# A change to a kernel

A Trainium2 kernel in raw Bass. Each change is traced through the code before it is run; then its result is given, and at the end why.

## The inputs

From the reference program:

~~~python
D_MODEL = 1024
BATCH = 1
SEQ = 1024
DEPTH = 1
DEC_BATCH = 8
DEC_SEQ = 4
PAST_LEN = 2048
PAGE_SIZE = 128
M_HEADS = 4
M_HEAD_DIM = D_MODEL // 8
D_A = M_HEADS * M_HEAD_DIM
CONV_W = 4
M_CHUNK = 128
N_HEADS = 8
HEAD_DIM = D_MODEL // 16
D_B = N_HEADS * HEAD_DIM
KV_GROUPS = 2
HEADS_PER_GROUP = N_HEADS // KV_GROUPS
KV_W = KV_GROUPS * HEAD_DIM
CMP_STRIDE = 16
CMP_BLOCK = 2 * CMP_STRIDE
SLC_BLOCK = 64
N_SELECT = 16
WINDOW = 512
Q_BLOCK = 128
D_FF = -(-8 * D_MODEL // (3 * 256)) * 256
RMS_EPS = 1e-6
NEG = -1e30
BIG = 1e30
SIZES = (2 * D_A, D_A, D_A, M_HEADS, M_HEADS, D_B, KV_W, KV_W, KV_W, KV_W, KV_W, KV_W, 3 * N_HEADS, 2 * D_MODEL)
SPLITS = tuple(int(s) for s in np.cumsum(SIZES)[:-1])
D_IN = sum(SIZES)
kernel_name = "hybrid_mlstm_nsa_decoder_step"
~~~

The reference program's inputs, by name, type and shape:

~~~text
x_prompt: float32 [1, 1024, 1024]
x_sample: float32 [8, 4, 1024]
cache_k_cmp: float32 [1, 160, 128, 2, 64]
cache_v_cmp: float32 [1, 160, 128, 2, 64]
cache_k_slc: float32 [1, 160, 128, 2, 64]
cache_v_slc: float32 [1, 160, 128, 2, 64]
state_k_win: float32 [1, 8, 512, 2, 64]
state_v_win: float32 [1, 8, 512, 2, 64]
state_conv: float32 [1, 8, 3, 1024]
state_C: float32 [1, 8, 4, 128, 128]
state_n: float32 [1, 8, 4, 128]
state_m: float32 [1, 8, 4]
page_table: int32 [8, 16]
norm_mix: float32 [1, 1024]
w_in: float32 [1, 1024, 5408]
b_in: float32 [1, 5408]
conv_w: float32 [1, 4, 1024]
conv_b: float32 [1, 1024]
cmp_pos_k: float32 [1, 32, 64]
cmp_pos_v: float32 [1, 32, 64]
cmp_proj_k: float32 [1, 64, 64]
cmp_proj_v: float32 [1, 64, 64]
m_norm: float32 [1, 512]
w_a: float32 [1, 512, 1024]
w_b: float32 [1, 512, 1024]
w_o: float32 [1, 1024, 1024]
norm_ffn: float32 [1, 1024]
w_ffn_in: float32 [1, 1024, 5632]
w_ffn_out: float32 [1, 2816, 1024]
norm_final: float32 [1024]
~~~

## The kernel

This version passes the check below. Parts that the changes do not touch are left out, as marked.

~~~python
import math
from contextlib import ExitStack
import numpy as np
import concourse.bass as bass
from concourse import mybir
F32 = mybir.dt.float32
I32 = mybir.dt.int32
F32R = mybir.dt.float32r
U32 = mybir.dt.uint32
ALU = mybir.AluOpType
ACT = mybir.ActivationFunctionType
AX = mybir.AxisListType
P = 128
DM = 1024
KD = DM // P
# ... lines 16 to 18 left out
TOK = SEQ + NS_TOK
QT = SEQ // P
TT = QT + 1
# ... lines 22 to 25 left out
NH, HD, NG = 8, 64, 2
HG = NH // NG
GD = NG * HD
STRIDE, CBLK = 16, 32
# ... lines 30 to 33 left out
DFF = 2816
FT = DFF // P
EPS = 1e-6
# ... lines 37 to 44 left out
R_VS, R_VW, R_END = 0, 128, 288
CH = TOK // 3
NCH = TOK // CH
FFN_RAW = 3
XT = CH // 4
TOKEN_CHUNKS = [(0, 512), (512, 512), (1024, NS_TOK)]
class Chain:
    def __init__(self, eng, sem, start=0):
        self.eng, self.sem, self.n = eng, sem, start
# ... lines 54 to 59 left out
        for bank, cols in pieces:
# ... lines 61 to 65 left out
    k.ident = k.sb("ident", [P, P])
# ... lines 67 to 76 left out
class Compress:
# ... lines 78 to 87 left out
        off = spare
# ... lines 89 to 101 left out
    def load_weights(self, sp):
        k = self.k
        for half in range(2):
            for kv, src in enumerate((k.cmp_pos_k, k.cmp_pos_v)):
                rows = src[0, half * STRIDE:(half + 1) * STRIDE].rearrange("j d -> (j d)").partition_broadcast(P)
                sp.dma_start(self.w_pos[2 * kv + half][:].rearrange("p j d -> p (j d)"), rows).then_inc(self.s_w, 16)
        sp.wait_ge(self.s_zero, 1)
        for kv, src in enumerate((k.cmp_proj_k, k.cmp_proj_v)):
            for g in range(NG):
                rows = slice(g * HD, (g + 1) * HD)
# ... lines 112 to 125 left out
    def load_prompt(self, pool, s_rows, n_rows):
# ... lines 127 to 129 left out
        for half in range(2):
            rows = k.cmp_pos_v[0, half * STRIDE:(half + 1) * STRIDE].rearrange("j d -> (j d)")
# ... lines 132 to 134 left out
        for kv, src in enumerate((k.o_k_cmp, k.o_v_cmp)):
# ... lines 136 to 161 left out
    def turn(self, pe, u):
# ... lines 163 to 165 left out
        sums, ident = self.half_sums[u % 2], self.k.ident
# ... lines 167 to 199 left out
class ChunkGates:
# ... lines 201 to 355 left out
    def turn_sample_columns(self, pe):
        pe.wait_ge(self.s_exp, 3)
        pe.wait_ge(self.s_cols_out, 1)
        pe.transpose(self.spread[0:NS_TOK, :], self.k.q_s[:], self.k.ident[:]).then_inc(self.s_cols, 1)
# ... lines 360 to 362 left out
        src = self.spread[0:NS_TOK, :].rearrange("p (q x) -> p q x", q=4)[:, :, 0:MH]
# ... lines 364 to 382 left out
def stage_project(k):
    nc, ps = k.nc, k.ps
    KB, NRAW, NSPLIT, LEAD = 4, 2, 3, 2
    PER = KD // KB
# ... lines 387 to 393 left out
    NTURN = JQ
    rows_of = ("kc", "vc", "ks", "kw", "vs", "vw")
    x_all = k.at("x_all", k.ROWS_OFF, [P, TT, DM])
    square = k.at("x_square", k.ROWS_OFF + TT * DM * 4, [P, DM])
    off = k.RING_OFF
# ... lines 399 to 410 left out
    off = k.AT_OFF + 2 * TOK * 4
# ... lines 412 to 428 left out
    s_const, s_ss, s_rstd, s_h = k.sem("constants"), k.sem("sum_squares"), k.sem("rstd_ready"), k.sem("h_ready")
    s_table, s_idx, s_iota, s_chain = k.sem("table_loaded"), k.sem("indices_ready"), k.sem("lanes"), k.sem("proj_chain")
    s_xt, s_xh, s_xl, s_xout = k.sem("norm_x_turned"), k.sem("hT_h_ready"), k.sem("hT_l_ready"), k.hT_stored
    s_raw = [k.sem(f"fm_raw_full{i}") for i in range(NRAW)]
    s_wh, s_wl, s_used = k.sem("fm_w_h"), k.sem("fm_w_l"), k.sem("fm_block_used")
# ... lines 434 to 469 left out
    with nc.Block() as block:
        @block.sync
        def _(sp):
# ... lines 473 to 476 left out
            def load(n):
                if n >= NRAW:
                    sp.wait_ge(s_wl, n - NRAW + 1)
                for cols, src in w_cols(n // PER, n % PER * KB):
                    sp.dma_start(raw[n % NRAW][:, :, cols], src).then_inc(s_raw[n % NRAW], 16)
            def store(j):
# ... lines 483 to 485 left out
                rows = staged[r][:] if r < 4 else k.rows[:, :, (R_VS, R_VW)[r - 4]:(R_VS, R_VW)[r - 4] + GD]
# ... lines 487 to 491 left out
                sp.dma_start(o_p[0, 0].rearrange("(t p) g d -> p t (g d)", p=P), rows[:, t0:QT, :]).then_inc(done, 16)
                if t0:
                    for b in range(NB):
                        dst = o_s[0, b, WIN - NT:].rearrange("t g d -> t (g d)")
                        sp.dma_start(dst, rows[NT * b:NT * (b + 1), QT, :]).then_inc(rest, 16)
                else:
                    sp.dma_start(o_s[0].rearrange("b t g d -> (b t) (g d)"), rows[0:NS_TOK, QT, :]).then_inc(rest, 16)
# ... lines 499 to 505 left out
            for n in range(NRAW, NBK):
                load(n)
                j, late = n // PER - 4, n % PER == 0
# ... lines 509 to 537 left out
        def _(pool):
            pool.memset(k.vector_rows[:], 0.0).then_inc(s_clear, 1)
            pool.memset(k.ones[:], 1.0).then_inc(s_const, 1)
            pool.memset(k.ident[:], 0.0).then_inc(s_const, 1)
# ... lines 542 to 567 left out
        def _(act):
            rows = k.vector_rows
# ... lines 570 to 581 left out
            ):
                act.dma_start(rows[first:first + n, :], src).then_inc(s_rows, 16)
            for col, a, b in ((0, C_I, C_F), (32, C_F, C_AQ), (64, C_G, C_MRG)):
                act.dma_start(rows[k.c_b_small:k.c_b_small + 1, col:col + b - a], k.b_in[0:1, a:b]).then_inc(s_rows, 16)
# ... lines 586 to 589 left out
            for tt in range(TT):
# ... lines 591 to 594 left out
                if tt:
                    act.wait_ge(s_ss, tt)
                act.activation(square[0:r, :], x_all[0:r, tt, :], ACT.Square,
                               accum_out=k.ss_x[0:r, tt:tt + 1]).then_inc(s_ss, 1)
            act.wait_ge(s_rstd, 1)
            act.activation(k.rstd_x[:], k.rstd_x[:], ACT.Sqrt).then_inc(s_rstd, 1)
            def split(n):
                if n >= NBK:
                    return
                act.wait_ge(s_raw[n % NRAW], full_at[n])
                if n >= NSPLIT:
                    act.wait_ge(s_used, n - NSPLIT + 1)
                act.copy(w_h[n % NSPLIT][:], raw[n % NRAW][:]).then_inc(s_wh, 1)
# ... lines 608 to 616 left out
            def evac(j):
                kind, i = feats[j]
                act.wait_ge(s_used, PER * (j + 1))
# ... lines 620 to 677 left out
            for n in range(NBK + 4):
# ... lines 679 to 682 left out
                turned = 1 <= j <= NTURN
# ... lines 684 to 701 left out
        def _(dve):
# ... lines 703 to 712 left out
            dve.wait_ge(s_ss, TT)
            dve.tensor_scalar(k.rstd_x[:], k.ss_x[:], 1.0 / DM, EPS, ALU.mult, ALU.add).then_inc(s_rstd, 1)
            dve.wait_ge(s_rstd, 2)
            dve.reciprocal(k.rstd_x[:], k.rstd_x[:]).then_inc(s_rstd, 1)
# ... lines 717 to 783 left out
        def _(pe):
# ... lines 785 to 787 left out
            pe.transpose(ps[:, 6, 0:k.NCOL], k.vector_rows[:], k.ident[0:k.NCOL, 0:k.NCOL]).then_inc(s_rows_t, 1)
# ... lines 789 to 811 left out
            def turn_tail(i):
# ... lines 813 to 819 left out
                pe.transpose(ps[:, 6, P:P + NB * (CW - 1)], past_rows[:, i * P:(i + 1) * P],
                             k.ident[0:NB * (CW - 1), 0:NB * (CW - 1)]).then_inc(s_tail, 1)
            for n in range(NBK):
# ... lines 823 to 829 left out
                for kt in range(KB):
# ... lines 831 to 834 left out
                    if kt == KB - 1:
                        mm.then_inc(s_used, 1)
# ... lines 837 to 857 left out
def stage_mlstm(k):
    nc, ps = k.nc, k.ps
    V1 = MD + 1
    off = k.SPARE_OFF
# ... lines 862 to 869 left out
    weight = work("mlstm_E", [P, MH, P])
# ... lines 871 to 873 left out
    off = k.WORK_OFF
# ... lines 875 to 912 left out
    s_hn, s_hnt, s_at, s_out, s_chain = (k.sem("hn_ready"), k.sem("hn_turned"), k.sem("aT_ready"),
# ... lines 914 to 917 left out
    S = QT
    BACK = S // 2 + 1
# ... lines 920 to 928 left out
    with nc.Block() as block:
        @block.sync
        def _(sp):
# ... lines 932 to 936 left out
            sp.dma_start(k.o_C[1][0].rearrange("b h k v -> k (b h) v"), C_s[:, :, 0:MD]).then_inc(s_out, 16)
# ... lines 938 to 1000 left out
        def _(pe):
            pe.wait_ge(n_n, 16)
            pe.transpose(ps[:, DC, 0:NB * MH], n_in[:], k.ident[0:NB * MH, 0:NB * MH]).then_inc(s_nt, 1)
# ... lines 1004 to 1037 left out
            for c in range(S + 1):
# ... lines 1039 to 1072 left out
                else:
                    for b in range(NB):
                        if b <= BACK - 1:
                            late = S - BACK + 1 + b
                            if b:
                                pe.wait_ge(s_at, late)
# ... lines 1079 to 1089 left out
            pe.transpose(ps[0:NB * MH + MH, KT, 0:P], n_cols[:], k.ident[:]).then_inc(s_nt, 1)
        @block.scalar
        def _(act):
# ... lines 1093 to 1113 left out
            def root(lot):
                c0, c1, n = lots[lot]
                act.wait_ge(s_var, lot + 1)
                act.activation(tmp[0:n, c0:c1, :], tmp[0:n, c0:c1, :], ACT.Sqrt).then_inc(s_root, 1)
# ... lines 1118 to 1128 left out
            for c in range(S):
# ... lines 1130 to 1134 left out
                if c < 3 * NG:
# ... lines 1136 to 1138 left out
                    act.copy(h, src).then_inc(s_keys_h, 1)
# ... lines 1140 to 1149 left out
            act.dma_start(k.o_n[1][0].rearrange("b h k -> (b h) k"), n_rows[0:NB * MH, :]).then_inc(s_out, 16)
            act.dma_start(k.o_n[0][0, 0], n_rows[NB * MH:, :]).then_inc(s_out, 16)
        @block.vector
        def _(dve):
# ... lines 1154 to 1219 left out
            def scale_and_shift(lot):
# ... lines 1221 to 1227 left out
                dve.tensor_scalar(v, v, EPS, None, ALU.add).then_inc(s_var, 1)
# ... lines 1229 to 1269 left out
def stage_nsa_prompt(k):
    nc, ps = k.nc, k.ps
# ... lines 1272 to 1276 left out
    off = k.CMP_END
# ... lines 1278 to 1289 left out
    off = k.ATTN_OFF
# ... lines 1291 to 1330 left out
    s_turn, s_pv, s_out = k.sem("probs_turned"), k.sem("pv_product"), k.sem("nsa_out")
# ... lines 1332 to 1341 left out
    with nc.Block() as block:
# ... lines 1343 to 1378 left out
        def _(pe):
# ... lines 1380 to 1407 left out
            def turn(x):
# ... lines 1409 to 1420 left out
                mm.then_inc(s_turn, 1)
            def pv(x):
                b, n, (branch, kt, _, m) = tiles[x]
                g, _ = batches[b]
                if n == 0 and b:
                    pe.wait_ge(s_out, b)
# ... lines 1427 to 1448 left out
        def _(act):
            def exp_slc(u):
# ... lines 1451 to 1454 left out
                act.activation(s[:, 0:keys], s[:, 0:keys], ACT.Exp, bias=top[:, u % NS, 0:1], scale=-1.0,
                               accum_out=sums[b % 2][:, i:i + 1]).then_inc(s_ea, 1)
            def exp_win_cmp(u):
# ... lines 1458 to 1460 left out
                for br, (a, m) in ((WINB, (SEQ, min(batches[b][1] + 1, WT) * P)), (CMP, (SEQ + LW, NCB))):
                    ins = act.activation(s[:, a:a + m], s[:, a:a + m], ACT.Exp, bias=top[:, u % NS, br:br + 1], scale=-1.0,
                                         accum_out=sums[b % 2][:, br * HG + i:br * HG + i + 1])
                ins.then_inc(s_eb, 1)
            def high_part(x):
                b, n, (_, _, _, m) = tiles[x]
                act.wait_ge(s_turn, x + 1)
                if x >= NPT:
                    act.wait_ge(s_pv, x - NPT + 1)
                act.copy(pt_h[x % NPT][0:m, :], ps[0:m, 4 + x % NTB, :]).then_inc(s_ph, 1)
            def out_part(b):
                g, _ = batches[b]
                act.wait_ge(s_pv, first_tile[b + 1])
                if b:
                    act.wait_ge(s_out, b)
                act.copy(part[own_rows(g), :], ps[other_rows(g), 7, :]).then_inc(s_part, 1)
            for n in range(3 * NG):
                src, h, _ = value_parts(n)
                act.copy(h, src).then_inc(s_vh, 1)
# ... lines 1480 to 1491 left out
        def _(dve):
            link = Chain(dve, s_chain)
            def room(u):
                b = u // HG
                if b >= 2:
                    dve.wait_ge(s_turn, first_tile[b - 1])
# ... lines 1498 to 1547 left out
            def out_sum(b):
# ... lines 1549 to 1551 left out
                dve.tensor_tensor(k.bT[own, :, qt * P:(qt + 1) * P], ps[own, 7, :].rearrange("p (i q) -> p i q", i=HG),
                                  part[own, :].rearrange("p (i q) -> p i q", i=HG), ALU.add).then_inc(s_out, 1)
# ... lines 1554 to 1574 left out
def stage_nsa_samples(k):
    nc, ps = k.nc, k.ps
    HALF = NB // 2
    R = NH * NT
# ... lines 1579 to 1585 left out
    off = k.KT_OFF
# ... lines 1587 to 1596 left out
    before = k.at("block_before", off, [P, NBLK, NBLK])
    off += NBLK * NBLK * 4
    assert off <= k.CMP_OFF
    off = k.QK_OFF
    score = k.at("sample_scores", off, [P, CMP + P])
    off += (CMP + P) * 4
    NX = 4
# ... lines 1604 to 1641 left out
    s_x = [k.sem(f"sample_rows_loaded{i}") for i in range(NX)]
    s_xw = [k.sem(f"window_rows_loaded{i}") for i in range(2)]
    s_turn, s_scores, s_cmp_scores = k.sem("s_k_turned"), k.sem("s_scores_done"), k.sem("s_cmp_scores")
# ... lines 1645 to 1647 left out
    s_p, s_pv, s_out, s_slc_used = k.sem("s_probs_ready"), k.sem("s_pv_product"), k.sem("s_out_evac"), k.sem("s_x_used")
# ... lines 1649 to 1659 left out
    with nc.Block() as block:
# ... lines 1661 to 1675 left out
        def _(pool):
            link = Chain(pool, s_chain_p)
            def gather(n):
                h, kv, b = loads[n]
                if n >= NX:
                    pool.wait_ge(s_slc_used, n - NX + 1)
                cache = (k.cache_k_slc, k.cache_v_slc)[kv]
                pool.indirect_dma_start(
# ... lines 1684 to 1686 left out
                    .then_inc(s_x[n % NX], 16)
# ... lines 1688 to 1719 left out
        def _(pe):
            lot = [0]
            def turn(tiles):
# ... lines 1723 to 1727 left out
                mm.then_inc(s_turn, 1)
# ... lines 1729 to 1733 left out
            for h in range(2):
                for b in range(HALF):
                    bb = HALF * h + b
                    rows = slice(R * b, R * (b + 1))
                    n = 2 * HALF * h + b
                    if b == 0 and h:
                        pe.wait_ge(s_out, h)
# ... lines 1741 to 1748 left out
                    if b == 2:
# ... lines 1750 to 1752 left out
                        pe.matmul(ps[:, 6 + x_ % 2, 0:NBLK], same[:], part[:], start=True, stop=True).then_inc(s_turn, 1)
                        lot[0] += 1
                    pe.wait_ge(s_x[n % NX], 16 * (n // NX + 1))
# ... lines 1756 to 1776 left out
                for b in range(HALF):
# ... lines 1778 to 1780 left out
                    pe.wait_ge(s_x[n % NX], 16 * (n // NX + 1))
# ... lines 1782 to 1795 left out
                pe.transpose(ps[:, 4, 0:P], o_rows[:], k.ident[:]).then_inc(s_ot, 1)
        def evacuate(eng, copy, which, h, n):
# ... lines 1798 to 1800 left out
            eng.wait_ge(s_turn, x_ + 1)
            src = ps[:, 6 + x_ % 2, :]
            if n == IMP:
                if h:
                    eng.wait_ge(s_ranked, h)
                copy(imp[:], src[:, 0:NBLK]).then_inc(s_ev[which], 1)
                return
            n -= n > IMP
            if n < HALF * KLOTS:
# ... lines 1810 to 1814 left out
                copy(dst, src).then_inc(s_ev[which], 1)
# ... lines 1816 to 1819 left out
            if a + 4 <= STRIDE + WA:
                copy(pt[:, a:a + 4, :].rearrange("p c q -> p (c q)"), src).then_inc(s_ev[which], 1)
# ... lines 1822 to 1826 left out
        def _(act):
            for h in range(2):
                act.wait_ge(s_neg, 2 * h + 1)
                act.activation(score[:, CMP:CMP + NC], score[:, CMP:CMP + NC], ACT.Exp, bias=neg_tops[:, 2:3],
                               accum_out=sums[:, 2:3]).then_inc(s_exp, 1)
# ... lines 1832 to 1836 left out
                act.activation(score[:, WINC:WNEW + NS_TOK], score[:, WINC:WNEW + NS_TOK], ACT.Exp,
                               bias=neg_tops[:, 1:2], accum_out=sums[:, 1:2]).then_inc(s_exp, 1)
# ... lines 1839 to 1841 left out
        def _(dve):
            link = Chain(dve, s_chain)
            dve.wait_ge(s_iota, 6)
            for g in range(NG):
                rows = slice(g * HD, (g + 1) * HD)
# ... lines 1847 to 1876 left out
            for h in range(2):
# ... lines 1878 to 1887 left out
                link(dve.reciprocal(factor[:, 2:3], sums[:, 2:3]))
# ... lines 1889 to 1929 left out
                link(dve.reciprocal(factor[:, 0:2], sums[:, 0:2]))
# ... lines 1931 to 1939 left out
                for g in range(NG):
                    rows = slice(g * HD, (g + 1) * HD)
                    src = ps[rows, 4, 0:R * HALF].rearrange("p (b g i t) -> p b g i t", b=HALF, g=NG, i=HG)[:, :, g]
                    t0 = SEQ + h * HALF * NT
                    dst = k.bT[rows, :, t0:t0 + HALF * NT].rearrange("p i (b t) -> p b i t", b=HALF)
                    ins = dve.tensor_copy(dst, src)
                ins.then_inc(s_out, 1)
def stage_merge(k):
    nc, ps = k.nc, k.ps
    KB = 4
    NRAW, NSPLIT, LEAD = 5, 3, 2
    act_bytes = HG * TOK * 4
    raw = [k.at(f"merge_raw{i}", k.ROWS_OFF + i * KB * 512, [P, KB, P]) for i in range(NRAW)]
    free = k.ROWS_OFF + NRAW * KB * 512
    b_l, b_h = k.at("bT_l", k.VA_OFF, [P, HG, TOK], F32R), k.at("bT_h", free, [P, HG, TOK], F32R)
    assert free + act_bytes <= k.VA_OFF
    a_l, a_h = k.at("aT_l", k.AT_OFF, [P, MH, TOK], F32R), k.at("aT_h", k.VA_OFF + act_bytes, [P, MH, TOK], F32R)
    assert k.VA_OFF + 2 * act_bytes <= k.AT_OFF
    off = k.QK_OFF
# ... lines 1959 to 1966 left out
    assert off <= k.TOP
    off = k.SPARE2_OFF
    sig = [k.at(f"merge_sigmoid{i}", off + i * TOK * 4, [P, NCH, CH]) for i in range(2)]
    tmp = k.at("merge_product", off + 2 * TOK * 4, [P, NCH, CH])
    assert off + 3 * TOK * 4 <= k.HT_OFF
    k.ffn_raw = [k.at(f"ffn_raw{i}", k.ROWS_OFF + i * KD * 512, [P, KD, P]) for i in range(FFN_RAW)]
    k.s_ffn_raw = [k.sem(f"ffn_raw_full{i}") for i in range(FFN_RAW)]
    off = k.ROWS_OFF + FFN_RAW * KD * 512
    x_rows = k.at("x_rows", off, [P, TT, DM])
    off += TT * DM * 4
    ss = k.at("x1_square_sums", off, [P, TOK])
    square = [k.at(f"x1_square{i}", off + (1 + i) * TOK * 4, [P, TOK]) for i in range(2)]
    assert off + 3 * TOK * 4 <= k.QK_OFF
# ... lines 1980 to 1989 left out
    n_dma, full_at = [0] * NRAW, []
    for n, (src, _, _) in enumerate(blocks):
        n_dma[n % NRAW] += NG if src == "b" else 1
        full_at.append(16 * n_dma[n % NRAW])
    s_raw = [k.sem(f"merge_raw_full{i}") for i in range(NRAW)]
    s_h, s_l, s_used = k.sem("w_h_ready"), k.sem("w_l_ready"), k.sem("w_block_used")
    s_xh, s_xl = k.sem("operand_h_ready"), k.sem("operand_l_ready")
    s_hx = [k.sem(f"hT_h_loaded{i}") for i in range(KD // 2)]
    s_sig, s_mul, s_y = k.sem("merge_sigmoids"), k.sem("merge_products"), k.sem("y_ready")
    s_x = [k.sem(f"x_cols_loaded{i}") for i in range(XG)]
    s_xt, s_xt_copied, s_x1 = k.sem("x_turned"), k.sem("xT_copied"), k.sem("x1_ready")
    s_sq, s_ss, s_tot, s_rs = k.sem("x1_squared"), k.sem("x1_summed"), k.sem("x1_totals"), k.sem("x1_roots")
# ... lines 2002 to 2009 left out
    with nc.Block() as block:
        @block.sync
        def _(sp):
# ... lines 2013 to 2015 left out
            for n, (src, kt, f) in enumerate(blocks):
# ... lines 2017 to 2019 left out
                if n >= NRAW:
                    sp.wait_ge(s_l, n - NRAW + 1)
                slot, full = raw[n % NRAW], s_raw[n % NRAW]
# ... lines 2023 to 2026 left out
                elif src == "a":
                    sp.dma_start(slot[:], w_a[:, :, cols]).then_inc(full, 16)
                elif src == "o":
                    sp.dma_start(slot[:], w_o[:, kt:kt + KB, cols]).then_inc(full, 16)
                else:
                    c = C_MRG + (src == "gate_b") * DM + f * P
# ... lines 2033 to 2039 left out
        def _(pool):
            for f in range(KD):
                pool.wait_ge(s_mul, 2 * (f + 1))
                pool.tensor_tensor(y[:, f, :], y[:, f, :], flat(tmp), ALU.add).then_inc(s_y, 1)
            pool.wait_ge(s_used, NM)
            xp = k.x_prompt[0].rearrange("(t p) d -> p t d", p=P)
            for i in range(XG):
                cols = slice(i * DM // XG, (i + 1) * DM // XG)
# ... lines 2048 to 2050 left out
            for f in range(1, KD):
                pool.wait_ge(s_sq, f + 1)
                if f > 1:
                    pool.wait_ge(s_ss, f - 1)
                pool.tensor_tensor(ss[:], ss[:], square[f % 2][:], ALU.add).then_inc(s_ss, 1)
        @block.scalar
        def _(act):
            def split(n):
                if n >= NBK:
                    return
                act.wait_ge(s_raw[n % NRAW], full_at[n])
                if n >= NSPLIT:
                    act.wait_ge(s_used, n - NSPLIT + 1)
                act.copy(w_h[n % NSPLIT][:], raw[n % NRAW][:]).then_inc(s_h, 1)
            for n in range(LEAD):
                split(n)
            for kd in range(MH):
                act.copy(a_h[:, kd, :], k.aT[:, kd, :]).then_inc(s_xh, 1)
            for n, (src, _, f) in enumerate(blocks[:NM]):
                split(n + LEAD)
                if n == 0:
                    for kd in range(HG):
                        act.copy(b_h[:, kd, :], k.bT[:, kd, :]).then_inc(s_xh, 1)
                if src.startswith("gate") and ends[n]:
                    part = int(src == "gate_b")
                    act.wait_ge(s_used, n + 1)
                    if f:
                        act.wait_ge(s_mul, 2 * f - 1 + part)
# ... lines 2079 to 2081 left out
            act.wait_ge(s_used, LAST_GATE)
            for kd in range(KD):
                act.wait_ge(s_y, kd + 1)
                act.copy(y_h[:, kd, :], y[:, kd, :]).then_inc(s_xh, 1)
            def square_tile(f):
                act.wait_ge(s_x1, f + 1)
                if f >= 3:
                    act.wait_ge(s_ss, f - 2)
                act.activation(square[f % 2][:] if f else ss[:], k.x1[:, f, :], ACT.Square).then_inc(s_sq, 1)
            for f in range(KD):
                for j, (a, m) in enumerate(TOKEN_CHUNKS):
                    act.wait_ge(s_xt, 3 * f + j + 1)
                    act.copy(k.x1[:, f, a:a + m], ps[:, 6 + (3 * f + j) % 2, 0:m]).then_inc(s_xt_copied, 1)
# ... lines 2095 to 2099 left out
            for c in range(NCH):
                act.wait_ge(s_ms, c + 1)
                act.activation(k.rs[:, chunk(c)], k.rs[:, chunk(c)], ACT.Sqrt).then_inc(s_rs, 1)
        @block.vector
        def _(dve):
            def split(n):
# ... lines 2106 to 2108 left out
                dve.tensor_tensor(w_l[n % NSPLIT][:], raw[n % NRAW][:], w_h[n % NSPLIT][:].bitcast(F32), ALU.subtract)\
# ... lines 2110 to 2117 left out
            for n, (src, _, f) in enumerate(blocks[:NM]):
# ... lines 2119 to 2122 left out
                if src in "ab":
                    part = int(src == "b")
                    dve.wait_ge(s_sig, 2 * f + part + 1)
                    dve.wait_ge(s_used, n + 1)
                    if part == 0:
                        dst = y[:, f, :].rearrange("p (c n) -> p c n", c=NCH)
                    else:
                        if f:
                            dve.wait_ge(s_y, f)
                        dst = tmp[:]
                    dve.tensor_tensor(dst, sig[part][:], banks(product[n]), ALU.mult).then_inc(s_mul, 1)
            for kd in range(KD):
                split_operand(y, y_h, y_l, kd, MH + HG + kd)
            for f in range(KD):
# ... lines 2137 to 2139 left out
                dve.wait_ge(s_used, n + 2)
                dve.wait_ge(s_xt_copied, 3 * (f + 1))
                x1 = k.x1[:, f, :].rearrange("p (c n) -> p c n", c=NCH)
                dve.tensor_tensor(x1, x1, banks(product[n]), ALU.add).then_inc(s_x1, 1)
            for c in range(NCH):
                dve.wait_ge(s_tot, c + 1)
                dve.tensor_scalar(k.rs[:, chunk(c)], ps[:, c, 0:CH], 1.0 / DM, EPS, ALU.mult, ALU.add).then_inc(s_ms, 1)
            for c in range(NCH):
                dve.wait_ge(s_rs, c + 1)
                dve.reciprocal(k.rs[:, chunk(c)], k.rs[:, chunk(c)])
        @block.tensor
        def _(pe):
# ... lines 2152 to 2154 left out
            for n, (src, kt0, f) in enumerate(blocks):
                p = product[n]
                if kt0 == 0:
                    if src.startswith("gate") and p:
                        pe.wait_ge(s_sig, 2 * f + int(src == "gate_b"))
                    elif src in "ab" and p > 1:
                        pe.wait_ge(s_mul, 2 * f + int(src == "b"))
                    elif src == "o" and f < 2:
                        pe.wait_ge(s_sig, 2 * KD)
                        pe.wait_ge(s_mul, 2 * KD)
                    elif src == "o":
# ... lines 2166 to 2168 left out
                for kt in range(KB):
                    if f == 0 and src.startswith("gate"):
                        pe.wait_ge(s_hx[(kt0 + kt) // 2], 16)
                    elif f == 0:
# ... lines 2173 to 2175 left out
                mm.then_inc(s_used, 1)
                if src == "o" and kt0 == 0:
                    if f % (KD // XG) == 0:
                        pe.wait_ge(s_x[f // (KD // XG)], 32)
                    for j, (a, m) in enumerate(TOKEN_CHUNKS):
                        if 3 * f + j >= 2:
                            pe.wait_ge(s_xt_copied, 3 * f + j - 1)
                        for t in range(0, m, P):
                            r = min(P, m - t)
                            mm = pe.transpose(ps[:, 6 + (3 * f + j) % 2, t:t + r],
                                              x_rows[0:r, (a + t) // P, f * P:(f + 1) * P], k.ident[0:r, 0:r])
                        mm.then_inc(s_xt, 1)
            pe.wait_ge(s_x1, KD)
            pe.wait_ge(s_ss, KD - 1)
            for c in range(NCH):
                pe.matmul(ps[:, c, 0:CH], k.ones[:], ss[:, chunk(c)], start=True, stop=True).then_inc(s_tot, 1)
def stage_ffn(k):
    nc, ps = k.nc, k.ps
    HT = TOK // 2
    HC = HT // 2
    KB = KD
    NRAW, NSPLIT, LEAD = FFN_RAW, 3, 2
    raw, s_raw = k.ffn_raw, k.s_ffn_raw
# ... lines 2199 to 2204 stand in the diff
    w_l = [k.at(f"ffn_w_l{i}", off + (2 * i + 1) * KB * 512, [P, KB, P], F32R) for i in range(NSPLIT)]
    off += 2 * NSPLIT * KB * 512
    assert off <= k.TOP
    off = k.SPARE2_OFF + TOK * 4
    gu = [k.at(f"ffn_act{i}", off + i * HT * 4, [P, HT]) for i in range(2)]
# ... lines 2210 to 2216 stand in the diff
    NGU = len(half)
    for f in range(KD):
        half += [("down", kt, min(KB, FT - kt), f) for kt in range(0, FT, KB)]
    NH_ = len(half)
    blocks = [(hf,) + b for hf in range(2) for b in half]
    NBK = len(blocks)
    s_h, s_l, s_used = k.sem("ffn_w_h_ready"), k.sem("ffn_w_l_ready"), k.sem("ffn_block_used")
    s_t2, s_h2h, s_h2, s_h2b = (k.sem("h2_tile_ready"), k.sem("h2_h_ready"), k.sem("h2_ready_first_half"),
# ... lines 2225 to 2230 stand in the diff
        return t.rearrange("p (c n) -> p c n", c=2)
    def down_bank(f):
        return 2 * (f % 4)
    with nc.Block() as block:
        @block.sync
        def _(sp):
            w_gu = k.w_ffn_in[0].rearrange("(k p) n -> p k n", p=P)
            w_down = k.w_ffn_out[0].rearrange("(k p) n -> p k n", p=P)
# ... lines 2239 to 2244 stand in the diff
                else:
                    c = (src == "up") * DFF + f * P
                    w = w_gu[:, :, c:c + P]
                sp.dma_start(raw[n % NRAW][:, 0:m, :], w).then_inc(s_raw[n % NRAW], 16)
        @block.gpsimd
        def _(pool):
            for hf in range(2):
                for kd in range(KD if hf else 0):
                    u = KD * hf + kd
# ... lines 2254 to 2256 left out
                for f in range(FT):
                    u = FT * hf + f
# ... lines 2259 to 2262 left out
        def _(act):
            def split(n):
# ... lines 2265 to 2267 left out
                act.wait_ge(s_raw[n % NRAW], 16 * (n // NRAW + 1))
                if n >= NSPLIT:
                    act.wait_ge(s_used, n - NSPLIT + 1)
                act.copy(w_h[n % NSPLIT][:, 0:m, :], raw[n % NRAW][:, 0:m, :]).then_inc(s_h, 1)
            def h2_tile(u):
                act.wait_ge(s_t2, u + 1)
                act.copy(h2_h[:, u % KD, :], h2[u % 2][:]).then_inc(s_h2h, 1)
            def act_high(u):
                act.wait_ge(s_mul, u + 1)
                act.copy(act_h[:, u % FT, :], gu[u % 2][:]).then_inc(s_ah, 1)
            for n in range(LEAD):
                split(n)
            for kd in range(KD):
                h2_tile(kd)
# ... lines 2282 to 2287 stand in the diff
                    act.wait_ge(s_used, n + 1)
# ... lines 2289 to 2294 stand in the diff
                    if hf == 0:
                        h2_tile(KD + f)
        @block.vector
        def _(dve):
            def split(n):
                if n >= NBK:
                    return
                m = blocks[n][3]
                dve.wait_ge(s_h, n + 1)
                dve.tensor_tensor(w_l[n % NSPLIT][:, 0:m, :], raw[n % NRAW][:, 0:m, :],
                                  w_h[n % NSPLIT][:, 0:m, :].bitcast(F32), ALU.subtract).then_inc(s_l, 1)
            def h2_tile(hf, kd):
                u = KD * hf + kd
                if 2 <= u < KD + 2:
                    dve.wait_ge(s_h2, u - 1)
                elif u >= 2:
                    dve.wait_ge(s_h2b, u - KD - 1)
                tokens = slice(hf * HT, (hf + 1) * HT)
                dve.scalar_tensor_tensor(h2[u % 2][:], k.x1[:, kd, tokens],
# ... lines 2314 to 2320 left out
                    h2_tile(0, kd + 1)
                dve.wait_ge(s_h2h, kd + 1)
                dve.tensor_tensor(h2_l[:, kd, :], h2[kd % 2][:], h2_h[:, kd, :].bitcast(F32), ALU.subtract)\
                   .then_inc(s_h2, 1)
            for n, (hf, src, kt, m, f) in enumerate(blocks):
                split(n + LEAD)
                u = FT * hf + f
                if src == "up":
                    dve.wait_ge(s_silu, u + 1)
# ... lines 2330 to 2335 stand in the diff
                        h2_tile(1, f)
                    if kt + m == FT:
                        dve.wait_ge(s_used, n + 1)
                        x1 = two(k.x1[:, f, hf * HT:(hf + 1) * HT])
                        dve.tensor_tensor(x1, x1, pair(down_bank(f)), ALU.add).then_inc(s_x2, 1)
        @block.tensor
        def _(pe):
            for n, (hf, src, kt0, m, f) in enumerate(blocks):
                u = FT * hf + f
                pe.wait_ge(s_l, n + 1)
                if src == "down":
                    if kt0 == 0:
                        if f < 4:
                            pe.wait_ge(s_mul, FT * (hf + 1) - (1 if f < 2 else 0))
                        else:
                            pe.wait_ge(s_x2, KD * hf + f - 3)
                    if f == 0:
                        pe.wait_ge(s_al, FT * hf + kt0 + m)
                    first_bank = down_bank(f)
                    x_h, x_l = act_h, act_l
                else:
                    if src == "gate" and f >= 2:
                        pe.wait_ge(s_mul, u - 1)
                    elif src == "gate" and hf:
# ... lines 2360 to 2365 stand in the diff
                        pe.wait_ge(s_h2b if hf else s_h2, kt + 1)
                    last = kt0 + kt == (FT if src == "down" else KD) - 1
# ... lines 2368 to 2376 stand in the diff
    square = k.at("final_square", off, [P, DM])
    off += DM * 4
    y = [k.at(f"final_rows{i}", off + i * DM * 4, [P, DM]) for i in range(3)]
    off += 3 * DM * 4
    ss = k.at("final_square_sums", off, [P, NX])
    rs = k.at("final_rstd", off + 64, [P, NX])
    s_w, s_turn, s_ss, s_rs, s_y = (k.sem("final_weight_loaded"), k.sem("final_turned"), k.sem("final_ss"),
                                    k.sem("final_rstd_ready"), k.sem("final_ready"))
    s_out = k.y_stored
    with nc.Block() as block:
        @block.sync
# ... lines 2388 to 2395 stand in the diff
                n_out[t % 3] += 16
                if m < XT:
                    sp.dma_start(k.y_sample.rearrange("b t d -> (b t) d"), y[t % 3][m:XT, :]).then_inc(s_out[t % 3], 16)
# ... lines 2399 to 2409 stand in the diff
                mm.then_inc(s_turn, 1)
# ... lines 2411 to 2440 stand in the diff
    BASE = 16512
    def __init__(self, nc, ctx):
        self.nc, self.ctx, self.low, self.stage_sems = nc, ctx, 0, []
    def at(self, name, offset, shape, dtype=F32):
        return self.nc.alloc_sbuf_tensor_at(name, shape, dtype, offset=self.BASE + offset)
    def sb(self, name, shape, dtype=F32):
        t = self.at(name, self.low, shape, dtype)
        size = 4
        for n in shape[1:]:
            size *= n
        self.low += (size + 31) // 32 * 32
        assert self.low <= self.HT_OFF
        return t
    def sem(self, name):
        s = self.nc.alloc_semaphore(name)
        self.stage_sems.append(s)
        return s
# ... lines 2458 to 2461 left out
    HT_OFF = 15104
    ROWS_OFF = HT_OFF + KD * TOK * 4
# ... lines 2464 to 2477 left out
def build(nc, ins, outs):
    with ExitStack() as ctx:
        k = Kit(nc, ctx)
        (k.x_prompt, k.x_sample, k.cache_k_cmp, k.cache_v_cmp, k.cache_k_slc, k.cache_v_slc, k.state_k_win,
         k.state_v_win, k.state_conv, k.state_C, k.state_n, k.state_m, k.page_table, k.norm_mix, k.w_in, k.b_in,
         k.conv_w, k.conv_b, k.cmp_pos_k, k.cmp_pos_v, k.cmp_proj_k, k.cmp_proj_v, k.m_norm, k.w_a, k.w_b, k.w_o,
         k.norm_ffn, k.w_ffn_in, k.w_ffn_out, k.norm_final) = ins
        k.y_prompt, k.y_sample = outs[0:2]
        (k.o_k_cmp, k.o_v_cmp, k.o_k_slc, k.o_v_slc, k.o_k_win, k.o_v_win, k.o_conv, k.o_C, k.o_n, k.o_m) = [
            tuple(outs[2 + 2 * n:4 + 2 * n]) for n in range(10)]
        k.ps = ctx.enter_context(nc.psum_tensor("banks", [P, 8, 512], F32))
# ... lines 2489 to 2494 stand in the diff
        k.decay = k.sb("decay", [P, MH, QT + NB])
        k.neg_m, k.q_p = k.sb("neg_m", [MH * QT, P]), k.sb("gates_by_chunk", [P, P])
        k.neg_m_s, k.q_s = k.sb("neg_m_samples", [MH, NS_TOK]), k.sb("gates_samples", [P, NS_TOK])
        k.kc_p, k.vc_p = k.sb("kcT_prompt", [P, HD]), k.sb("vc_prompt", [P, GD])
        k.gates, k.page_idx = k.sb("branch_gates", [P, TT, NH, 3]), k.sb("page_idx", [P, NB], I32)
        k.n_rows = k.sb("n_rows", [NB * MH + MH, P])
        k.SPARE_OFF = k.low
        k.hT_l = k.at("hT_l", k.HT_OFF, [P, KD, TOK], F32R)
        k.hT_copy = nc.dram_tensor("hT_copy", [2, P, KD, TOK], F32, kind="Internal").ap()
        k.rows = k.at("token_rows", k.ROWS_OFF, [P, TT, R_END])
# ... lines 2505 to 2513 left out
        k.x1 = k.at("x1T", k.HT_OFF, [P, KD, TOK])
# ... lines 2515 to 2520 left out
_INS = ["x_prompt", "x_sample", "cache_k_cmp", "cache_v_cmp", "cache_k_slc", "cache_v_slc", "state_k_win",
        "state_v_win", "state_conv", "state_C", "state_n", "state_m", "page_table", "norm_mix", "w_in", "b_in",
        "conv_w", "conv_b", "cmp_pos_k", "cmp_pos_v", "cmp_proj_k", "cmp_proj_v", "m_norm", "w_a", "w_b", "w_o",
        "norm_ffn", "w_ffn_in", "w_ffn_out", "norm_final"]
_OUTS = [(1, SEQ, DM), (NB, NT, DM)]
# ... lines 2526 to 2531 left out
def kernel(**inputs):
# ... lines 2533 to 2542 left out
    for i, shape in enumerate(_OUTS):
# ... lines 2544 to 2547 left out
~~~

## The check

Each version is built for the chip and then run in the instruction-level simulator with its race detector on. The run must end, and the outputs must be finite and agree with the reference within bounds. A version can fail by a data race, a semaphore race, a deadlock, NaN or inf, wrong values, a read of memory that it has not written, or a refusal by the build. The simulator fills memory that was never written with NaN and refuses most reads of bytes that still belong to an earlier tile.

## Change 1, to the kernel above

~~~diff
--- before.py
+++ after.py
@@ -2199,6 +2199,7 @@
     off = k.ROWS_OFF + NRAW * KB * 512
     h2_h, h2_l = (k.at(f"h2_{s}", off + i * KD * HT * 4, [P, KD, HT], F32R) for i, s in enumerate("hl"))
     off += 2 * KD * HT * 4
+    act_off = off
     act_h, act_l = (k.at(f"act_{s}", off + i * FT * HT * 4, [P, FT, HT], F32R) for i, s in enumerate("hl"))
     off += 2 * FT * HT * 4
     w_h = [k.at(f"ffn_w_h{i}", off + 2 * i * KB * 512, [P, KB, P], F32R) for i in range(NSPLIT)]
@@ -2210,7 +2211,8 @@
     off += 2 * HT * 4
     h2 = [k.at(f"h2_tile{i}", off + i * HT * 4, [P, HT]) for i in range(2)]
     off += 2 * HT * 4
-    assert off <= k.HT_OFF
+    k.early_ss, k.early_rs = k.at("early_square_sums", off, [P, 8]), k.at("early_rstd", off + 32, [P, 8])
+    assert off + 64 <= k.HT_OFF
     half = []
     for f in range(FT):
         half += [("gate", 0, KD, f), ("up", 0, KD, f)]
@@ -2225,6 +2227,23 @@
                                 k.sem("h2_ready_second_half"))
     s_silu, s_mul, s_ah, s_al, s_x2 = (k.sem("silu_done"), k.sem("act_multiplied"), k.sem("act_h_ready"),
                                        k.sem("act_l_ready"), k.sem("x2_ready"))
+    EARLY = HT // XT
+    late = [act_off + (i * FT + FT - 4) * HT * 4 for i in range(2)]
+    e_rows = [k.at(f"early_rows{i}", late[i], [P, DM]) for i in range(2)]
+    e_weight, e_square = (k.at(f"early_{name}", late[i] + 2 * HT * 4, [P, DM]) for i, name in enumerate(("weight", "square")))
+    assert DM * 4 <= 2 * HT * 4
+    e_ss, e_rs = k.early_ss, k.early_rs
+    s_ew, s_et, s_ec, s_ess, s_ems, s_ert, s_ers, s_ey = (
+        k.sem("early_weight_loaded"), k.sem("early_rows_turned"), k.sem("early_rows_copied"), k.sem("early_squared"), k.sem("early_mean_square"),
+        k.sem("early_root"), k.sem("early_rstd"), k.sem("early_rows_ready"))
+    def early_tile(hf, src, f, at):
+        t = (f - at) // 2
+        return t if hf and src in ("gate", "up") and f >= at and (f - at) % 2 == 0 and t < EARLY else None
+    def turned(t):
+        bank = 4 * (t0_f(t) % 2) + 2
+        return ps[0:XT, bank:bank + 2, :]
+    def t0_f(t):
+        return 2 * t
     def pair(bank):
         return ps[:, bank:bank + 2, 0:HC]
     def two(t):
@@ -2239,6 +2258,9 @@
             for n, (hf, src, kt, m, f) in enumerate(blocks):
                 if n < NRAW:
                     continue
+                if n == NH_ + NRAW + 2:
+                    sp.wait_ge(s_used, NH_)
+                    sp.dma_start(e_weight[:], k.norm_final.partition_broadcast(P)).then_inc(s_ew, 16)
                 sp.wait_ge(s_l, n - NRAW + 1)
                 if src == "down":
                     w = w_down[:, kt:kt + m, f * P:(f + 1) * P]
@@ -2282,6 +2304,19 @@
             for n, (hf, src, kt, m, f) in enumerate(blocks):
                 split(n + LEAD)
                 u = FT * hf + f
+                t = early_tile(hf, src, f, 4)
+                if t is not None and src == "gate":
+                    act.wait_ge(s_ey, t + 1)
+                    act.dma_start(k.y_prompt[0, t * XT:(t + 1) * XT], e_rows[t % 2][0:XT]).then_inc(k.y_early[t % 2], 16)
+                t = early_tile(hf, src, f, 2)
+                if t is not None and src == "gate":
+                    act.wait_ge(s_et, t + 1)
+                    if t >= 2:
+                        act.wait_ge(k.y_early[t % 2], 16 * (t // 2))
+                    act.copy(e_rows[t % 2][0:XT].rearrange("p (a n) -> p a n", a=2), turned(t)).then_inc(s_ec, 1)
+                if hf and src == "gate" and f == FT - 5:
+                    for i in range(2):
+                        act.wait_ge(k.y_early[i], 16 * EARLY // 2)
                 if src == "gate":
                     if f:
                         act_high(u - 1)
@@ -2289,6 +2324,16 @@
                     if u >= 2:
                         act.wait_ge(s_al, u - 1)
                     act.activation(two(gu[u % 2][:]), pair(4 * (f % 2)), ACT.Silu).then_inc(s_silu, 1)
+                    t = early_tile(hf, src, f, 2)
+                    if t is not None:
+                        act.wait_ge(s_ec, t + 1)
+                        act.activation(e_square[0:XT], e_rows[t % 2][0:XT], ACT.Square,
+                                       accum_out=e_ss[0:XT, t:t + 1]).then_inc(s_ess, 1)
+                elif src == "up":
+                    t = early_tile(hf, src, f, 2)
+                    if t is not None:
+                        act.wait_ge(s_ems, t + 1)
+                        act.activation(e_rs[0:XT, t:t + 1], e_rs[0:XT, t:t + 1], ACT.Sqrt).then_inc(s_ert, 1)
                 elif src == "down" and kt == 0:
                     if f == 0:
                         act_high(FT * hf + FT - 1)
@@ -2330,6 +2375,21 @@
                     dve.wait_ge(s_used, n + 1)
                     dve.tensor_tensor(two(gu[u % 2][:]), two(gu[u % 2][:]), pair(4 * (f % 2) + 2), ALU.mult)\
                        .then_inc(s_mul, 1)
+                    t = early_tile(hf, src, f, 2)
+                    if t is not None:
+                        rstd = e_rs[0:XT, t:t + 1]
+                        dve.wait_ge(s_ert, t + 1)
+                        dve.reciprocal(rstd, rstd).then_inc(s_ers, 1)
+                        dve.wait_ge(s_ers, t + 1)
+                        if t == 0:
+                            dve.wait_ge(s_ew, 16)
+                        rows = e_rows[t % 2][0:XT]
+                        dve.scalar_tensor_tensor(rows, rows, rstd, e_weight[0:XT], ALU.mult, ALU.mult).then_inc(s_ey, 1)
+                elif early_tile(hf, src, f, 2) is not None:
+                    t = early_tile(hf, src, f, 2)
+                    dve.wait_ge(s_ess, t + 1)
+                    dve.tensor_scalar(e_rs[0:XT, t:t + 1], e_ss[0:XT, t:t + 1], 1.0 / DM, EPS, ALU.mult, ALU.add)\
+                       .then_inc(s_ems, 1)
                 elif src == "down":
                     if kt == 0 and hf == 0:
                         dve.wait_ge(s_used, NGU)
@@ -2360,6 +2420,9 @@
                         pe.wait_ge(s_x2, KD - 2 + 2 * f)
                     first_bank = 4 * (f % 2) + 2 * int(src == "up")
                     x_h, x_l = h2_h, h2_l
+                t = early_tile(hf, src, f, 2)
+                if t is not None and src == "up":
+                    pe.wait_ge(s_ec, t + 1)
                 pieces = [(first_bank + c, slice(c * HC, (c + 1) * HC)) for c in range(2)]
                 for kt in range(m):
                     if src == "gate" and f == 0:
@@ -2368,9 +2431,16 @@
                     mm = split_product(pe, ps, w_h[n % NSPLIT], w_l[n % NSPLIT], kt, x_h, x_l, kt0 + kt, pieces,
                                        kt0 + kt == 0, last)
                 mm.then_inc(s_used, 1)
+                t = early_tile(hf, src, f, 1)
+                if t is not None and src == "up":
+                    pe.wait_ge(s_mul, u)
+                    pe.wait_ge(s_x2, KD)
+                    for j in range(KD):
+                        mm = pe.transpose(turned(t)[:, j // 4, j % 4 * P:(j % 4 + 1) * P], k.x1[:, j, t * XT:(t + 1) * XT], k.ident[:])
+                    mm.then_inc(s_et, 1)
 def stage_final(k):
     nc, ps = k.nc, k.ps
-    NX = TOK // XT
+    NX, T0 = TOK // XT, TOK // 2 // XT
     off = k.ROWS_OFF
     weight = k.at("final_weight", off, [P, DM])
     off += DM * 4
@@ -2388,8 +2458,8 @@
         def _(sp):
             sp.dma_start(weight[:], k.norm_final.partition_broadcast(P)).then_inc(s_w, 16)
             n_out = [0] * 3
-            for t in range(NX):
-                sp.wait_ge(s_y, t + 1)
+            for t in range(T0, NX):
+                sp.wait_ge(s_y, t - T0 + 1)
                 a, b = t * XT, (t + 1) * XT
                 m = max(0, min(b, SEQ) - a)
                 sp.dma_start(k.y_prompt[0, a:a + m], y[t % 3][0:m, :]).then_inc(s_out[t % 3], 16)
@@ -2399,11 +2469,13 @@
                     n_out[t % 3] += 16
             for i in range(3):
                 sp.wait_ge(s_out[i], n_out[i])
+            for i in range(2):
+                sp.wait_ge(k.y_early[i], 16 * T0 // 2)
         @block.tensor
         def _(pe):
-            for t in range(NX):
-                if t >= 3:
-                    pe.wait_ge(s_y, t - 2)
+            for t in range(T0, NX):
+                if t >= T0 + 3:
+                    pe.wait_ge(s_y, t - T0 - 2)
                 for f in range(KD):
                     mm = pe.transpose(ps[0:XT, 2 * (t % 3) + f // 4, (f % 4) * P:(f % 4 + 1) * P],
                                       k.x1[:, f, t * XT:(t + 1) * XT], k.ident[:])
@@ -2411,30 +2483,30 @@
         @block.scalar
         def _(act):
             def root(t):
-                act.wait_ge(s_rs, 3 * t + 1)
+                act.wait_ge(s_rs, 3 * (t - T0) + 1)
                 act.activation(rs[0:XT, t:t + 1], rs[0:XT, t:t + 1], ACT.Sqrt).then_inc(s_rs, 1)
-            for t in range(NX):
-                act.wait_ge(s_turn, t + 1)
-                if t:
-                    act.wait_ge(s_ss, t)
+            for t in range(T0, NX):
+                act.wait_ge(s_turn, t - T0 + 1)
+                if t > T0:
+                    act.wait_ge(s_ss, t - T0)
                 rows = ps[0:XT, 2 * (t % 3):2 * (t % 3) + 2, :].rearrange("p a n -> p (a n)")
                 act.activation(square[0:XT], rows, ACT.Square, accum_out=ss[0:XT, t:t + 1]).then_inc(s_ss, 1)
-                if t:
+                if t > T0:
                     root(t - 1)
             root(NX - 1)
         @block.vector
         def _(dve):
             dve.wait_ge(s_w, 16)
             n_out = 0
-            for t in range(NX):
+            for t in range(T0, NX):
                 r = rs[0:XT, t:t + 1]
-                dve.wait_ge(s_ss, t + 1)
+                dve.wait_ge(s_ss, t - T0 + 1)
                 dve.tensor_scalar(r, ss[0:XT, t:t + 1], 1.0 / DM, EPS, ALU.mult, ALU.add).then_inc(s_rs, 1)
-                dve.wait_ge(s_rs, 3 * t + 2)
+                dve.wait_ge(s_rs, 3 * (t - T0) + 2)
                 dve.reciprocal(r, r).then_inc(s_rs, 1)
-                dve.wait_ge(s_rs, 3 * t + 3)
-                if t >= 3:
-                    dve.wait_ge(s_out[t % 3], 16 * (t // 3))
+                dve.wait_ge(s_rs, 3 * (t - T0) + 3)
+                if t >= T0 + 3:
+                    dve.wait_ge(s_out[t % 3], 16 * ((t - T0) // 3))
                 rows = ps[0:XT, 2 * (t % 3):2 * (t % 3) + 2, :].rearrange("p a n -> p (a n)")
                 dve.scalar_tensor_tensor(y[t % 3][0:XT], rows, r, weight[0:XT], ALU.mult, ALU.mult).then_inc(s_y, 1)
 class Kit:
@@ -2489,6 +2561,7 @@
         (k.rows_stored, k.staged_stored, k.cmp_stored, k.hT_stored, k.windows_stored, k.tail_stored, k.m_stored,
          k.states_stored) = [ctx.enter_context(nc.semaphore(f"{name}_stored")) for name in
                              ("rows", "staged", "cmp_rows", "hT", "windows", "tail", "m", "states")]
+        k.y_early = [ctx.enter_context(nc.semaphore(f"y_early_stored{i}")) for i in range(2)]
         k.y_stored = [ctx.enter_context(nc.semaphore(f"y_stored{i}")) for i in range(3)]
         place_constants(k)
         k.gate_cols = k.sb("gate_cols", [P, TT, 4, MH])
~~~

### Trace

1. Hunks in order.
 - `stage_ffn` layout: `act_off`, and 64 bytes for `early_square_sums` and `early_rstd`.
 - Names: two `early_rows`, `early_weight` and `early_square` laid over act tiles 18 to 21, eight semaphores, `early_tile`, and `turned` (PSUM banks).
 - SP: a weight DMA at n == NH_+NRAW+2.
 - ACT: output DMA, copy, Square, Sqrt, and a wait at f == FT-5.
 - DVE: mean, reciprocal, scaling.
 - PE: a wait before "up" blocks and eight transposes after some of them.
 - `stage_final`: tiles T0..NX-1 only, with shifted counts.
 - `build`: `y_early` semaphores.

2. Constants. TOK = 1056, HT = 528, HC = 264, CH = 352, XT = 88, so EARLY = 6 and T0 = 6. Each half has 44 gate/up blocks and 24 down blocks, so NH_ = 68. `early_tile(...,1)` fires at f = 1,3,..,11, `(...,2)` at f = 2,4,..,12, `(...,4)` at f = 4,6,..,14, giving t = 0..5. Six tiles of 88 cover tokens 0..527, exactly the first half and all prompt rows.

3. Do the transposes hit a bank in use? `4 * (t0_f(t) % 2) + 2` with `2 * t` is always 2, so banks 2 and 3, the "up" banks of even f. After up f = 1, u = 23 and `pe.wait_ge(s_mul, u)` needs 23 products, the last being f = 0 of the second half, the reader of banks 2 and 3. Middle trip t = 3: f = 7, u = 29, product f = 6 is done. Last, t = 5: f = 11, u = 33, product f = 10 is done. Meanwhile ACT and DVE read banks 4 to 7 for odd f. The first half's down sums are out of the banks after `pe.wait_ge(s_x2, KD)`. No collision here.

4. Can the next "up" overwrite the transposed rows? Up f = 2+2t waits `pe.wait_ge(s_ec, t + 1)`, and ACT increments `s_ec` on its copy out of banks 2 and 3. The gate block between them writes banks 0 and 1. Each product starts again at `kt0 + kt == 0`, so it does not add to transposed data. Closed.

5. Is x1 final and unchanging when transposed? DVE adds to `k.x1[:, f, hf * HT:...]`. The first half's eight increments are awaited by `s_x2` >= 8, and the second half writes only columns from 528. The transposes read columns below 528. An input of [128, 88] gives [88, 128], inside one bank at `j % 4 * P`, with fp32 on both sides.

6. Overlay on the act tiles. One tile is 2112 bytes. `early_rows` takes 4096 of the 4224 bytes in tiles 18 and 19, of act_h for i = 0 and act_l for i = 1. Weight and square take tiles 20 and 21. Their last first-half readers are PE down matmuls. The ACT copy follows `s_et`, on a later PE instruction; the Trainium skill's TensorE page says matmuls start and complete in program order. The weight DMA waits `s_used` >= 68, the whole first half. PE itself waited for `s_al` before reading, which orders the older writers.

7. Are those bytes free again in the second half? `act_high` for tile 18 runs at gate f = 19. At gate f = 17 ACT waits both `y_early` at 48. Tiles t = 0,2,4 give 3 × 16 on one, t = 1,3,5 on the other, and the last DMA was issued at f = 14. The weight's last reader is the DVE scaling at t = 5, which `s_ey` >= 6 puts before that DMA. The act_l writer's lines (around 2259) are left out; `s_ah` is raised only by the ACT copies after the wait, and `s_al` is the count it feeds.

8. Row buffer reuse. Tile t = 2 is copied at gate f = 6 and waits `y_early[0]` >= 16, from the DMA issued at f = 4. Tile t = 5 waits `y_early[1]` >= 32, after the t = 3 DMA at f = 10, while it is itself copied at f = 12. Each semaphore has one DMA outstanding, since the next is issued only after that wait, so partial completions cannot mix.

9. Same-engine dependencies. The skill's VectorE page says its drain does not make a read-after-write safe. Reciprocal waits `s_ert`, the scaling waits `s_ers`, and Square waits `s_ec`. The mean waits `s_ess`, Sqrt waits `s_ems`. `early_square` is rewritten by ACT only after Sqrt's `s_ems` wait, which implies the former Square ended. Every column of `early_square_sums` is written before it is read.

10. Is there a cycle? For t = 0: PE up f = 1, transposes, ACT copy at gate f = 2, Silu after PE gate f = 2, Square, DVE mean at gate f = 2, ACT Sqrt in up f = 2, then DVE product and scaling. PE up f = 2 needs `s_l` 74; DVE split(73) ran at n = 71, before the mean. DVE split(75) needs `s_h` 76, which ACT gives before its Sqrt wait. SP's wait for 68 at n = 73 concerns blocks already loaded. ACT at gate f = 4 waits `s_ey` 1, from DVE in up f = 2, which needs only `s_h` 76 and `s_used` 74. No cycle; later trips shift this by four blocks.

11. DVE branch order: "up" takes the first arm, an early gate the new `elif`, and "down" yields None and falls through to its old arm. Nothing is displaced.

12. `stage_final`. Tile 6 uses banks 0 and 1 and `y[0]`. At t = 9 PE waits `s_y` 1 and DVE waits `s_out[0]` 16, both made by tile 6. Root thresholds run 1, 4, ..., 16, and DVE's run 2,3 to 17,18. Tile 11 has m = 56, and its other 32 rows go to the samples. Unwritten columns 0..5 of the sums are never read. SP waits 48 on each `y_early`.

13. Space: `off` before the 64 bytes is SPARE2_OFF + 4224 + 8448 = SPARE2_OFF + 12672, against 15104. It passes if SPARE2_OFF <= 2368. The lines that set it are left out, so the total cannot be formed. The semaphore total also rests on left-out lines; the addition is ten. Tensor and semaphore share the text "early_rstd"; nothing printed shows one namespace.

14. Weighing: no fault follows from the printed lines. The riskiest access is the early rows over act tiles 18 and 19, closed by the `y_early` waits at f == FT-5. What remains open includes the 64-byte growth and the semaphore total. The forecast is a pass.

Verdict before the run: it passes the check (chance of passing: 84 in 100).

### Result

The version passed the check. It also gave the right result on a Trainium2 chip.

## Why change 1 passed

A near version failed with a data race:

~~~text
PsumBankConflict: PSUM bank conflict (core 0): PE WRITE(banks) and the earlier DVE READ(banks) both use PSUM bank 2, partitions 0-31, and nothing orders them: the earlier instruction is DVE instruction #1587 and engine PE is only synchronized with DVE instructions through #1586.
Prior Instruction I-15392 : DVE TensorTensor wait:S[ffn_block_used]>=70 out=[dt.float32@ffn_act0_14026_set:[[528, 128], [1, 528]]] in=[dt.float32@ffn_act0_14026_set:[[528, 128], [1, 528]], dt.float32@banks_set+1024:[[4096, 128], [512, 2], [1, 264]]] op=AluOpType.mult  update:S[act_multiplied]++1
[cut]
~~~

From that version to this one (the hunks that bear on the fault; 3 others are left out):

~~~diff
--- before.py
+++ after.py
@@ -2318,6 +2327,6 @@
                     t = early_tile(hf, src, f, 2)
                     if t is not None:
-                        act.wait_ge(s_et, t + 1)
-                        act.activation(e_square[0:XT].rearrange("p (a n) -> p a n", a=KD), turned(), ACT.Square,
+                        act.wait_ge(s_ec, t + 1)
+                        act.activation(e_square[0:XT], e_rows[t % 2][0:XT], ACT.Square,
                                        accum_out=e_ss[0:XT, t:t + 1]).then_inc(s_ess, 1)
                 elif src == "up":
@@ -2415,4 +2421,7 @@
                     first_bank = 4 * (f % 2) + 2 * int(src == "up")
                     x_h, x_l = h2_h, h2_l
+                t = early_tile(hf, src, f, 2)
+                if t is not None and src == "up":
+                    pe.wait_ge(s_ec, t + 1)
                 pieces = [(first_bank + c, slice(c * HC, (c + 1) * HC)) for c in range(2)]
                 for kt in range(m):
@@ -2425,10 +2434,8 @@
                 t = early_tile(hf, src, f, 1)
                 if t is not None and src == "up":
-                    if t == 0:
-                        pe.wait_ge(s_x2, KD)
-                    else:
-                        pe.wait_ge(s_ey, t)
+                    pe.wait_ge(s_mul, u)
+                    pe.wait_ge(s_x2, KD)
                     for j in range(KD):
-                        mm = pe.transpose(ps[0:XT, j, HC:HC + P], k.x1[:, j, t * XT:(t + 1) * XT], k.ident[:])
+                        mm = pe.transpose(turned(t)[:, j // 4, j % 4 * P:(j % 4 + 1) * P], k.x1[:, j, t * XT:(t + 1) * XT], k.ident[:])
                     mm.then_inc(s_et, 1)
 def stage_final(k):
~~~

The easiest place to break is the first transpose group, which PE issues after the "up" block of f = 1 in the second half. `turned(0)` is PSUM banks 2 and 3, and DVE multiplies the f = 0 "up" product out of those banks. The line that orders the two is `pe.wait_ge(s_mul, u)`. With u = 23 it asks for 23 products, and the 23rd is f = 0 of the second half.

The near version lacked that wait. At t = 0 it had only `pe.wait_ge(s_x2, KD)`, and it wrote `ps[0:XT, j, HC:HC + P]` in all eight banks. Its message names DVE #1587 waiting for `ffn_block_used` >= 70, with output `ffn_act0` and input `banks_set+1024`, which is bank 2. That is the f = 0 product, and PE was synchronized only through #1586. The columns differ (0 to 263 against 264 to 391), but the checker works by bank and partitions. The Trainium skill's PSUM page also measures collisions on disjoint columns of one bank and quadrant.

On the other side, `pe.wait_ge(s_ec, t + 1)` keeps the next "up" matmuls in banks 2 and 3 behind ACT's copy. Square and scaling then read `e_rows` in SBUF, so those banks are released early.

The trace in hindsight. The forecast was right. Steps 3 and 4 decided it: they name banks 2 and 3, the 23-product wait and the `s_ec` wait, which are the lines that separate the near version.

Step 10 has one false claim: the DVE scaling in up f = 2 "needs only `s_h` 76 and `s_used` 74". It also waits `s_silu` 25, `s_ert` 1, `s_ers` 1 and `s_ew` 16. None of these closes a cycle, so the conclusion stands.

Step 7 rested on left-out lines for the act_l writer, and step 13 on left-out lines for SPARE2_OFF and the semaphore total. The pass settles the fit, the ten added semaphores and the shared text "early_rstd". It also shows no race reported on act_l. The chip run, reported separately, gave the right result.

To carry over. When PE writes are added between existing blocks that rotate through PSUM banks, find the last reader and the next writer of each bank touched, and check that a counted wait orders both; disjoint columns of one bank do not make the accesses safe.
